# A change to a kernel

A Trainium2 kernel in Tile for eight cores. Each change is traced through the code before it is run; then its result is given, and at the end why.

## The inputs

From the reference program:

~~~python
D_MODEL = 1024
BATCH = 1
SEQ = 256
DEPTH = 2
MIX_A = 512
SGU_GROUPS = 4
SGU_DG = MIX_A // SGU_GROUPS
CHUNK = 128
N_Q_HEADS = 8
N_KV_HEADS = 2
HEAD_DIM = 64
GQ = N_Q_HEADS // N_KV_HEADS
MIX_B = N_Q_HEADS * HEAD_DIM
MIX_WIDTH = MIX_A + MIX_B
WINDOW = 128
BLOCK = 128
N_BUCKETS = 32
MAX_DISTANCE = 128
D_FF = 2816
IN_COLS = 2 * MIX_A + MIX_B + 2 * N_KV_HEADS * HEAD_DIM
EPS = 1e-6
NEG_INF = -1e30
kernel_name = "hybrid_sgu_swa_macaron_encoder"
_drawn_inputs = setup_float32
def setup_float32(seed: int = 0) -> dict:
    key = jax.random.key(0)
    ks = jax.random.split(key, 20)
    f = jnp.float32
    nrm = lambda k, shape, scale: jax.random.normal(k, shape, f) * scale
    gain = lambda k, shape: 1.0 + 0.05 * jax.random.normal(k, shape, f)
    return {
        "x": jax.random.normal(ks[0], (BATCH, SEQ, D_MODEL), f),
        "ffn1_norm": gain(ks[1], (DEPTH, D_MODEL)),
        "ffn1_w_in": nrm(ks[2], (DEPTH, D_MODEL, 2 * D_FF), D_MODEL ** -0.5),
        "ffn1_w_out": nrm(ks[3], (DEPTH, D_FF, D_MODEL), D_FF ** -0.5),
        "mix_norm": gain(ks[4], (DEPTH, D_MODEL)),
        "w_mix_in": nrm(ks[5], (DEPTH, D_MODEL, IN_COLS), D_MODEL ** -0.5),
        "sgu_norm": gain(ks[6], (DEPTH, MIX_A)),
        "sgu_w": nrm(ks[7], (DEPTH, SGU_GROUPS, CHUNK, CHUNK), 0.5 * CHUNK ** -0.5),
        "sgu_b": gain(ks[8], (DEPTH, SGU_GROUPS, CHUNK)),
        "q_norm": gain(ks[9], (DEPTH, HEAD_DIM)),
        "k_norm": gain(ks[10], (DEPTH, HEAD_DIM)),
        "sink": nrm(ks[11], (DEPTH, N_Q_HEADS), 0.5),
        "rel_bias": nrm(ks[12], (N_BUCKETS, N_Q_HEADS), 0.5),
        "w_mix_out": nrm(ks[13], (DEPTH, MIX_WIDTH, D_MODEL), MIX_WIDTH ** -0.5),
        "ffn2_norm": gain(ks[14], (DEPTH, D_MODEL)),
        "ffn2_w_in": nrm(ks[15], (DEPTH, D_MODEL, 2 * D_FF), D_MODEL ** -0.5),
        "ffn2_w_out": nrm(ks[16], (DEPTH, D_FF, D_MODEL), D_FF ** -0.5),
    }
def setup_float32(seed=0):
    import zlib
    import numpy as np
    out = dict(_drawn_inputs(seed))
    spreads = {}
    factors = {'sgu_norm': 3.929, 'q_norm': 8.0, 'k_norm': 8.0, 'sink': 8.0}
    for name, (base, spread) in spreads.items():
        noise = np.random.default_rng([zlib.crc32(name.encode()), seed]).standard_normal(out[name].shape)
        drawn = base * np.exp(spread * noise) if base else spread * noise
        out[name] = __import__('jax').numpy.asarray(drawn.astype(out[name].dtype))
    for name, factor in factors.items():
        out[name] = (out[name] * factor).astype(out[name].dtype)
    return out
def setup_inputs():
    return {k: jnp.asarray(v).astype(jnp.bfloat16) for k, v in setup_float32(0).items()}
~~~

## The kernel

This version passes the check below. Lines that stand in the diff are not repeated here, as marked.

~~~python
import math
import ml_dtypes
import numpy as np
from concourse import mybir
import concourse.bass as bass
BF = mybir.dt.bfloat16
HF = mybir.dt.float16
F32 = mybir.dt.float32
A = mybir.AluOpType
AF = mybir.ActivationFunctionType
AX = mybir.AxisListType
ET = mybir.EngineType
G8 = [list(range(8))]
ALL = ("core_a", "core_b", "hbm")
D = 1024
EPS = 1e-6
GC = math.sqrt(2.0 / math.pi)
def input_shard_spec():
    return {
        "ffn1_w_out": (None, ALL, None),
        "ffn2_w_out": (None, ALL, None),
        "mix_norm": (None, ALL),
        "ffn2_norm": (None, ALL),
        "sgu_norm": (None, ALL),
        "sgu_w": (None, ("core_a", "core_b"), None, None),
        "sgu_b": (None, ("core_a", "core_b"), None),
        "sink": (None, ALL),
        "rel_bias": (None, ALL),
    }
def _bucket(rel):
    nb, max_dist = 16, 128
    ret = (rel > 0).astype(np.int32) * nb
    n = np.abs(rel)
    me = nb // 2
    large = me + (np.log(np.maximum(n, 1).astype(np.float32) / me) / math.log(max_dist / me) * (nb - me)).astype(np.int32)
# ... lines 36 to 53 stand in the diff
    PE, V, S, P = nc.tensor, nc.vector, nc.scalar, nc.gpsimd
# ... lines 55 to 61 stand in the diff
        tc.sbuf_pool(name="sb", bufs=2) as sb,
# ... lines 63 to 77 stand in the diff
        gcol = wp.tile([128, 15], F32, name="gcol")
        wg, wu, wo = {}, {}, {}
        for l in range(2):
            for f in (1, 2):
                wg[f, l] = wp.tile([128, 8, 352], BF, name=f"wg{f}{l}")
                wu[f, l] = wp.tile([128, 8, 352], BF, name=f"wu{f}{l}")
# ... lines 84 to 166 stand in the diff
                    s = cc.sems[sem_i[0]]
                    sem_i[0] += 1
                    inc = cc.remote_dma_broadcast_einops(dst[:], src[:], remote_sem=s, rearrange="R p S f -> S p R f")
                    cc.wait_inc(s, inc, acquire=[dst[:]])
                def ag(dst, src, pat="R p f -> S p R f"):
                    s = cc.sems[sem_i[0]]
                    sem_i[0] += 1
                    inc = cc.remote_dma_broadcast_einops(dst[:], src[:], remote_sem=s, repeat=pat)
                    cc.wait_inc(s, inc, acquire=[dst[:]])
                xin, rows, invc = [None, None], [None, None], [None, None]
                xold, xg = [None, None], [None, None]
                xin0 = [wp.tile([128, 8, 128], HF, name=f"xin0{h}") for h in range(2)]
# ... lines 179 to 224 stand in the diff
                    pu = ps.tile([128, 2, 128], F32, name="pu", tag="u")
                    pu2 = ps.tile([128, 128], F32, name="pu2", tag="u2")
                    def mm(o, w, c):
                        for r in range(8):
                            PE.matmul(o, w[:, r, c[0] : c[1]], xi[:, r, :], start=(r == 0), stop=(r == 7))
                    mm(pg[:, 0, :], g_w, cols[0])
                    iv = invc[h] if rows[h] is None else stat_col(h, True)
                    mm(pg[:, 1, :], g_w, cols[1])
# ... lines 233 to 264 stand in the diff
                    o1 = ps.tile([128, 4, 128], F32, name="o1", tag="o1")
                    for k in range(3):
                        if last:
                            PE.matmul(o0[:].rearrange("p a b -> p (a b)"), hh[:, k, :], w[:, k, 0:512], start=(k == 0), stop=(k == 2))
                            PE.matmul(o1[:].rearrange("p a b -> p (a b)"), hh[:, k, :], w[:, k, 512:1024], start=(k == 0), stop=(k == 2))
                        else:
# ... lines 271 to 467 stand in the diff
                flush(1)
~~~

## The check

Each version is built for the chip and then run in the instruction-level simulator with its race detector on. The run must end, and the outputs must be finite and agree with the reference within bounds. A version can fail by a data race, a semaphore race, a deadlock, NaN or inf, wrong values, a read of memory that it has not written, or a refusal by the build. The simulator fills memory that was never written with NaN and refuses most reads of bytes that still belong to an earlier tile. Tile gives a tile its slot at its first write; tiles of one tag take their slots in the order in which the code first writes them, while other ready work may be reordered; a deadlock over slots is found when the kernel is built. The race detector takes semaphore waits and drains, with what follows from them, as order. Queue order serves between TensorE's matmuls and transposes, except in the row-tile case below; on another engine it does not order a compute instruction's write after an earlier compute instruction's read, whatever the distance. It also counts as data races, when nothing orders them, two engines on one PSUM bank and 32-partition quadrant, reads included; two matmuls from different row tiles of one tiling mode into one bank and quadrant; and two Pool instructions in which different Q7 cores both read or both write the same 16 partitions, the cores being counted from each operand's start partition. A wait on an engine's compute instruction covers its earlier compute instructions. Most reads of SBUF or PSUM bytes last written under another tensor's name are refused, padding included.

## Change 1, to the kernel above

~~~diff
--- before.py
+++ after.py
@@ -36,18 +36,12 @@
     large = np.minimum(large, nb - 1)
     return ret + np.where(n < me, n, large).astype(np.int32)
 def _consts():
-    c = np.zeros((128, 128 + 128 + 512 + 128), np.float32)
-    c[:, 0:128] = np.eye(128)
-    c[:, 128:256] = np.eye(128) * 0.25
+    c = np.zeros((33, 512), np.float32)
     t = np.arange(512) - 255
     b = _bucket(t)
     ok = np.abs(t) <= 128
     for i in range(512):
-        if ok[i]:
-            c[b[i], 256 + i] = 1.0
-        else:
-            c[32, 256 + i] = 1.0
-    c[:, 768:896] = 1.0
+        c[b[i] if ok[i] else 32, i] = 1.0
     return c.astype(ml_dtypes.bfloat16)
 def kernel(tc, ins, outs):
     nc = tc.nc
@@ -55,7 +49,6 @@
     x, out = ins["x"], outs[0]
     const_d = nc.inline_tensor(_consts(), name="k_consts")
     vskew = nc.dram_tensor("vskew", [128, 512], BF, kind="Internal")
-    NF = 5 * 4 * 2 + 10
     with (
         tc.sbuf_pool(name="wp", bufs=1) as wp,
         tc.sbuf_pool(name="rp", bufs=1) as rp,
@@ -63,15 +56,19 @@
         tc.psum_pool(name="ps", bufs=1) as ps,
     ):
         pid = nc.sync.partition_id()
-        ppid = nc.gpsimd.partition_id()
         NSTAGE = 6
         ra = [[rp.tile([128, 8, 128], HF, name=f"ra{s}{h}") for h in range(2)] for s in range(NSTAGE)]
         rg = [[rp.tile([128, 8, 128], HF if s < 5 else BF, name=f"rg{s}{h}") for h in range(2)] for s in range(NSTAGE)]
         rs = [[rp.tile([8, 128], BF, name=f"rs{s}{h}") for h in range(2)] for s in range(NSTAGE - 1)]
         shared = [t[:] for grp in (ra, rg, rs) for pr in grp for t in pr]
-        cst = wp.tile([128, 896], BF, name="cst")
-        ident, ident4 = cst[:, 0:128], cst[:, 128:256]
-        ones = cst[:, 768:896]
+        cst = wp.tile([33, 512], BF, name="cst")
+        ident = wp.tile([128, 128], BF, name="ident")
+        identh = wp.tile([128, 128], HF, name="identh")
+        idhalf = wp.tile([128, 128], HF, name="idhalf")
+        identf = wp.tile([128, 128], F32, name="identf")
+        ones = wp.tile([128, 1], BF, name="ones")
+        mhalf = wp.tile([128, 2], F32, name="mhalf")
+        tiny = wp.tile([128, 4], F32, name="tiny")
         xa = [wp.tile([128, 1024], BF, name=f"xa{h}") for h in range(2)]
         xo = [wp.tile([128, 128], BF, name=f"xo{h}") for h in range(2)]
         grow = wp.tile([15, 128], BF, name="grow")
@@ -84,83 +81,83 @@
                 wo[f, l] = wp.tile([128, 3, 1024], BF, name=f"wo{f}{l}")
         wm = [wp.tile([128, 8, 384], BF, name=f"wm{l}") for l in range(2)]
         wmo = [wp.tile([128, 1024], BF, name=f"wmo{l}") for l in range(2)]
-        wsn = [wp.tile([128, 128], BF, name=f"wsn{l}") for l in range(2)]
+        wsn = wp.tile([128, 2, 128], BF, name="wsn")
         wsT = [wp.tile([128, 128], BF, name=f"wsT{l}") for l in range(2)]
-        gq = [wp.tile([128, 64], BF, name=f"gq{l}") for l in range(2)]
-        gk = [wp.tile([128, 64], BF, name=f"gk{l}") for l in range(2)]
-        gs = [wp.tile([128, 64], BF, name=f"gs{l}") for l in range(2)]
+        gq = wp.tile([128, 2, 64], BF, name="gq")
+        gk = wp.tile([128, 2, 64], BF, name="gk")
+        gs = wp.tile([128, 2, 64], BF, name="gs")
+        gqk = wp.tile([128, 2, 64], F32, name="gqk")
         snk = wp.tile([128, 2], BF, name="snk")
+        nsnk = wp.tile([128, 2], F32, name="nsnk")
         relc = wp.tile([33, 1], BF, name="relc")
         bias = [wp.tile([128, 256], BF, name=f"bias{h}") for h in range(2)]
         vb16 = wp.tile([128, 512], BF, name="vb16")
         Stile = [[wp.tile([128, 257], F32, name=f"S{l}{h}") for h in range(2)] for l in range(2)]
-        def ld_gate(f, l):
+        wq = []
+        def dep(a, b):
+            tc.add_manual_dep(a.ins, b.ins.name, mybir.DependencyInfo(mybir.DependencyClass.Sync, mybir.DependencyReason.DATA), reason="pace")
+        def release(n, inst=None):
+            for _ in range(n):
+                if wq:
+                    i = wq.pop(0)()
+                    if inst is not None:
+                        dep(i, inst)
+        def ld_in(f, l):
             w = ins[f"ffn{f}_w_in"][l, :, :]
-            return [
-                nc.sync.dma_start(out=wg[f, l][:, 4 * c : 4 * c + 4, :], in_=w[512 * c : 512 * c + 512, bass.ds(pid * 352, 352)].rearrange("(r p) c -> p r c", p=128))
-                for c in range(2)
-            ]
-        def ld_up(f, l):
-            w = ins[f"ffn{f}_w_in"][l, :, :]
-            return [
-                nc.sync.dma_start(out=wu[f, l][:, 4 * c : 4 * c + 4, :], in_=w[512 * c : 512 * c + 512, bass.ds(pid * 352 + 2816, 352)].rearrange("(r p) c -> p r c", p=128))
-                for c in range(2)
-            ]
+            def one(t, o, c):
+                return lambda: nc.sync.dma_start(out=t[f, l][:, 4 * c : 4 * c + 4, :], in_=w[512 * c : 512 * c + 512, bass.ds(pid * 352 + o, 352)].rearrange("(r p) c -> p r c", p=128))
+            wq.extend([one(wg, 0, 0), one(wg, 0, 1), one(wu, 2816, 0), one(wu, 2816, 1)])
         def ld_out(f, l):
             w = ins[f"ffn{f}_w_out"][l, :, :]
-            return [
-                nc.sync.dma_start(out=wo[f, l][:, 0:2, :], in_=w[0:256, :].rearrange("(a p) d -> p a d", p=128)),
-                nc.sync.dma_start(out=wo[f, l][32:128, 2, :], in_=w[256:352, :]),
-            ]
+            wq.append(lambda: nc.sync.dma_start(out=wo[f, l][:, 0, :], in_=w[0:128, :]))
+            wq.append(lambda: nc.sync.dma_start(out=wo[f, l][:, 1, :], in_=w[128:256, :]))
+            wq.append(lambda: nc.sync.dma_start(out=wo[f, l][32:128, 2, :], in_=w[256:352, :]))
         def ld_mix(l):
             w = ins["w_mix_in"][l, :, :]
             offs = [1024 + 64 * pid, 1536 + 64 * (pid // 4), 1664 + 64 * (pid // 4), 64 * pid, 512 + 64 * pid, 576 + 64 * pid - 128 * (pid % 2)]
-            r = [
-                nc.sync.dma_start(out=wm[l][:, :, 64 * i : 64 * i + 64], in_=w[:, bass.ds(o, 64)].rearrange("(r p) c -> p r c", p=128))
-                for i, o in enumerate(offs)
-            ]
+            def one(i, o):
+                return lambda: nc.sync.dma_start(out=wm[l][:, :, 64 * i : 64 * i + 64], in_=w[:, bass.ds(o, 64)].rearrange("(r p) c -> p r c", p=128))
+            wq.extend(one(i, o) for i, o in enumerate(offs))
             v = ins["w_mix_out"][l, :, :]
-            r.append(nc.sync.dma_start(out=wmo[l][0:64, :], in_=v[bass.ds(64 * pid, 64), :]))
-            r.append(nc.sync.dma_start(out=wmo[l][64:128, :], in_=v[bass.ds(64 * pid + 512, 64), :]))
-            return r
+            wq.append(lambda: nc.sync.dma_start(out=wmo[l][0:64, :], in_=v[bass.ds(64 * pid, 64), :]))
+            wq.append(lambda: nc.sync.dma_start(out=wmo[l][64:128, :], in_=v[bass.ds(64 * pid + 512, 64), :]))
         with tc.manual_schedule(engines={ET.PE, ET.DVE, ET.Activation, ET.Pool, ET.SP}):
+            V.memset(tiny[:], 0.0)
+            S.activation(tiny[:, 1:2], tiny[:, 0:1], AF.Silu)
+            ld_in(1, 0)
+            ld_out(1, 0)
+            ld_mix(0)
+            for f, l in ((2, 0), (1, 1)):
+                ld_in(f, l)
+                ld_out(f, l)
+            ld_mix(1)
+            ld_in(2, 1)
+            ld_out(2, 1)
             nc.sync.dma_start(out=xa[0][:], in_=x[0, 0:128, :])
-            nc.scalar.dma_start(out=cst[:], in_=const_d[:, :])
-            nc.scalar.dma_start(out=grow[0:8, :], in_=ins["ffn1_norm"][0, :].rearrange("(s p) -> s p", p=128))
-            ld_gate(1, 0)
+            S.dma_start(out=grow[0:8, :], in_=ins["ffn1_norm"][0, :].rearrange("(s p) -> s p", p=128))
+            S.dma_start(out=cst[:], in_=const_d[:, :])
+            S.dma_start(out=relc[0:32, :], in_=ins["rel_bias"][:, :])
+            release(2)
             nc.sync.dma_start(out=xa[1][:], in_=x[0, 128:256, :])
-            ld_up(1, 0)
+            release(2)
             for h in range(2):
                 nc.sync.dma_start(out=xo[h][:], in_=x[0, 128 * h : 128 * h + 128, bass.ds(pid * 128, 128)])
-            ld_out(1, 0)
+            nc.sync.dma_start(out=grow[8:9, :], in_=ins["ffn1_norm"][1:2, bass.ds(pid * 128, 128)])
+            S.dma_start(out=grow[9:11, :], in_=ins["mix_norm"][:, :])
+            S.dma_start(out=grow[11:13, :], in_=ins["ffn2_norm"][:, :])
+            S.dma_start(out=grow[13:15, :], in_=ins["sgu_b"][:, 0, :])
+            release(3)
+            V.memset(ones[:], 1.0)
+            V.memset(mhalf[:], -0.5)
             for f in (1, 2):
                 for l in range(2):
-                    P.memset(wo[f, l][0:32, 2, :], 0.0)
-            P.dma_start(out=grow[8:9, :], in_=ins["mix_norm"][0:1, :])
-            P.dma_start(out=grow[9:10, :], in_=ins["ffn2_norm"][0:1, :])
-            P.dma_start(out=grow[10:11, :], in_=ins["ffn1_norm"][1:2, bass.ds(ppid * 128, 128)])
-            P.dma_start(out=grow[11:12, :], in_=ins["mix_norm"][1:2, :])
-            P.dma_start(out=grow[12:13, :], in_=ins["ffn2_norm"][1:2, :])
-            P.dma_start(out=grow[13:15, :], in_=ins["sgu_b"][:, 0, :])
-            ld_mix(0)
-            P.memset(relc[32:33, :], -1.0e30)
-            P.dma_start(out=relc[0:32, :], in_=ins["rel_bias"][:, :])
-            P.dma_start(out=snk[:], in_=ins["sink"].rearrange("l o -> o l").partition_broadcast(128).rearrange("p o l -> p (o l)"))
-            for l in range(2):
-                P.dma_start(out=gq[l][:], in_=ins["q_norm"][l : l + 1, :].partition_broadcast(128).rearrange("p o l -> p (o l)"))
-                P.dma_start(out=gk[l][:], in_=ins["k_norm"][l : l + 1, :].partition_broadcast(128).rearrange("p o l -> p (o l)"))
-                P.dma_start(out=gs[l][:], in_=ins["sgu_norm"][l : l + 1, :].partition_broadcast(128).rearrange("p o l -> p (o l)"))
-                nc.sync.dma_start(out=wsn[l][:], in_=ins["sgu_w"][l, 0, :, :])
-            ld_gate(2, 0)
-            ld_up(2, 0)
-            ld_out(2, 0)
-            ld_gate(1, 1)
-            ld_up(1, 1)
-            ld_out(1, 1)
-            ld_mix(1)
-            ld_gate(2, 1)
-            ld_up(2, 1)
-            ld_out(2, 1)
+                    V.memset(wo[f, l][0:32, 2, :], 0.0)
+            V.memset(relc[32:33, :], -1.0e30)
+            P.memset(identf[:], 0.0)
+            P.affine_select(out=identf[:], in_=identf[:], compare_op=A.not_equal, fill=1.0, base=0, pattern=[[-1, 128]], channel_multiplier=1)
+            V.tensor_copy(ident[:], identf[:])
+            V.tensor_copy(identh[:], identf[:])
+            V.tensor_scalar(out=idhalf[:], in0=identf[:], scalar1=0.5, scalar2=None, op0=A.mult)
             with tc.collective(replica_groups=G8, shared_outs=shared, sems=len(shared)) as cc:
                 sem_i = [0]
                 def a2a(dst, src):
@@ -179,46 +176,44 @@
                 def init_half(h):
                     pt = ps.tile([128, 8, 128], BF, name=f"pt{h}", tag=("o0", "o1")[h])
                     for r in range(8):
-                        PE.transpose(pt[:, r, :], xa[h][:, 128 * r : 128 * r + 128], ident)
+                        PE.transpose(pt[:, r, :], xa[h][:, 128 * r : 128 * r + 128], ident[:])
                     sq = sb.tile([128, 1024], BF, name="sq0", tag="sq0")
                     ss = sb.tile([128, 1], F32, name="ss0", tag=f"ss0{h}")
                     S.activation(sq[:], xa[h][:], AF.Square, accum_out=ss[:])
                     if h == 0:
                         pgc = ps.tile([128, 8], BF, name="pgc", tag="st")
-                        PE.transpose(pgc[:], grow[0:8, :], cst[0:8, 0:8])
+                        PE.transpose(pgc[:], grow[0:8, :], ident[0:8, 0:8])
                         V.tensor_copy(gcol[:, 0:8], pgc[:])
-                    V.tensor_tensor(out=xin0[h][:], in0=pt[:], in1=gcol[:, 0:8].unsqueeze(2).to_broadcast([128, 8, 128]), op=A.mult)
+                    for c in range(2):
+                        V.tensor_tensor(out=xin0[h][:, 4 * c : 4 * c + 4, :], in0=pt[:, 4 * c : 4 * c + 4, :], in1=gcol[:, 4 * c : 4 * c + 4].unsqueeze(2).to_broadcast([128, 4, 128]), op=A.mult)
                     var = sb.tile([128, 1], F32, name="var0", tag=f"var{h}")
                     V.tensor_scalar(out=var[:], in0=ss[:], scalar1=1.0 / D, scalar2=EPS, op0=A.mult, op1=A.add)
                     iv = sb.tile([128, 1], HF, name="iv0", tag=f"iv{h}")
-                    P.tensor_tensor(out=iv[:], in0=var[:], in1=mhalf[:], op=A.pow)
+                    P.tensor_tensor(out=iv[:], in0=var[:], in1=mhalf[:, 0:1], op=A.pow)
                     invc[h] = iv
                     xin[h] = xin0[h]
                 def init_old(h):
                     px = ps.tile([128, 128], BF, name="px", tag="red")
-                    PE.transpose(px[:], xo[h][:], ident)
+                    PE.transpose(px[:], xo[h][:], ident[:])
                     xold[h] = sb.tile([128, 128], F32, name=f"xold{h}", tag=f"xold{h}")
                     V.tensor_copy(xold[h][:], px[:])
                     xg[h] = sb.tile([128, 128], F32, name=f"xg{h}", tag=f"xg{h}")
-                    V.tensor_scalar(out=xg[h][:], in0=px[:], scalar1=gcol[:, 8:9], scalar2=None, op0=A.mult)
-                mhalf = wp.tile([128, 4], F32, name="mhalf")
-                V.memset(mhalf[:], -0.5)
-                mhalf1 = mhalf
-                mhalf = mhalf[:, 0:1]
-                pend = [None, None]
+                    V.tensor_scalar(out=xg[h][:], in0=px[:], scalar1=gcol[:, 9:10], scalar2=None, op0=A.mult)
+                pend = [[], []]
+                NEXT = {9: 11, 11: 8, 8: 10, 10: 12}
                 def stat_col(h, bf):
                     pst = ps.tile([128, 1], F32, name="pst", tag="st")
-                    PE.matmul(pst[:], rows[h][:], ones[0:8, 0:1], start=True, stop=True)
+                    PE.matmul(pst[:], rows[h][:], ones[0:8, :], start=True, stop=True)
                     var = sb.tile([128, 1], F32, name="var", tag=f"var{h}")
                     V.tensor_scalar(out=var[:], in0=pst[:], scalar1=1.0 / D, scalar2=EPS, op0=A.mult, op1=A.add)
                     iv = sb.tile([128, 1], HF if bf else F32, name="iv", tag=f"iv{h}{bf}")
-                    P.tensor_tensor(out=iv[:], in0=var[:], in1=mhalf, op=A.pow)
+                    P.tensor_tensor(out=iv[:], in0=var[:], in1=mhalf[:, 0:1], op=A.pow)
                     return iv
-                def flush(h):
-                    if pend[h] is not None:
-                        f, pend[h] = pend[h], None
-                        f()
-                def ffn_in(h, f, l, hook):
+                def flush(h, n=9):
+                    for _ in range(n):
+                        if pend[h]:
+                            pend[h].pop(0)()
+                def ffn_in(h, f, l):
                     xi, g_w, u_w = xin[h], wg[f, l], wu[f, l]
                     cols = [(0, 128), (128, 256), (224, 352)]
                     pg = ps.tile([128, 3, 128], F32, name="pg", tag="g")
@@ -233,32 +228,28 @@
                     mm(pg[:, 2, :], g_w, cols[2])
                     mm(pu[:, 0, :], u_w, cols[0])
                     pbc = ps.tile([128, 128], F32, name="pbc", tag="st")
-                    PE.matmul(pbc[:], iv[:].to_broadcast([128, 128]), ident, start=True, stop=True)
+                    PE.matmul(pbc[:], iv[:].to_broadcast([128, 128]), identh[:], start=True, stop=True)
                     ibc = sb.tile([128, 128], HF, name="ibc", tag=f"ibc{h}")
                     S.activation(ibc[:], pbc[:], AF.Copy)
                     mm(pu[:, 1, :], u_w, cols[1])
-                    if hook:
-                        hook()
                     mm(pu2[:], u_w, cols[2])
                     gg = sb.tile([128, 3, 128], HF, name="gg", tag="gg")
                     V.tensor_tensor(out=gg[:], in0=pg[:], in1=ibc[:].unsqueeze(1).to_broadcast([128, 3, 128]), op=A.mult)
-                    th = sb.tile([128, 3, 128], HF, name="th", tag="th")
-                    S.activation(th[:], gg[:], AF.Tanh, scale=0.5)
+                    sl = sb.tile([128, 3, 128], HF, name="sl", tag="sl")
+                    S.activation(sl[:], gg[:], AF.Silu)
                     uu = sb.tile([128, 3, 128], HF, name="uu", tag="uu")
                     V.tensor_tensor(out=uu[:, 0:2, :], in0=pu[:], in1=ibc[:].unsqueeze(1).to_broadcast([128, 2, 128]), op=A.mult)
-                    aa = sb.tile([128, 3, 128], HF, name="aa", tag="aa")
-                    V.scalar_tensor_tensor(out=aa[:], in0=th[:], scalar=1.0, in1=gg[:], op0=A.add, op1=A.mult)
+                    V.tensor_tensor(out=uu[:, 2, :], in0=pu2[:], in1=ibc[:], op=A.mult)
                     hh = sb.tile([128, 3, 128], HF, name="hh", tag="hh")
-                    V.tensor_tensor(out=hh[:, 0:2, :], in0=aa[:, 0:2, :], in1=uu[:, 0:2, :], op=A.mult)
-                    V.tensor_tensor(out=uu[:, 2, :], in0=pu2[:], in1=ibc[:], op=A.mult)
-                    V.tensor_tensor(out=hh[:, 2, :], in0=aa[:, 2, :], in1=uu[:, 2, :], op=A.mult)
+                    V.tensor_tensor(out=hh[:], in0=sl[:], in1=uu[:], op=A.mult)
                     return hh
-                def evac_send(h, st, o0, o1):
+                def evac_send(h, st, o0, o1, n1):
                     po = sb.tile([128, 8, 128], HF, name="po", tag=f"po{h}")
-                    S.activation(po[:, 0:4, :], o0[:], AF.Copy)
-                    V.tensor_copy(po[:, 4:8, :], o1[:])
+                    V.tensor_copy(po[:, 0:4, :], o0[:])
+                    ev = S.activation(po[:, 4:8, :], o1[:], AF.Copy)
                     a2a(ra[st][h], po)
-                def ffn_out(h, f, l, st, last):
+                    release(n1, ev)
+                def ffn_out(h, f, l, st, last, mid=None):
                     hh = hhs[h]
                     w = wo[f, l]
                     o0 = ps.tile([128, 4, 128], F32, name="o0", tag="o0")
@@ -271,197 +262,223 @@
                             for d in range(8):
                                 o = (o0, o1)[d // 4]
                                 PE.matmul(o[:, d % 4, :], w[:, k, 128 * d : 128 * d + 128], hh[:, k, :], start=(k == 0 and d % 4 == 0), stop=(k == 2 and d % 4 == 3))
-                    evac_send(h, st, o0, o1)
+                        if k == 1 and mid:
+                            mid()
+                    evac_send(h, st, o0, o1, 2)
                 def reduce_to_next(h, st, idn, gi):
-                    def run():
+                    box = []
+                    def part1():
                         red = ps.tile([128, 128], F32, name="red", tag="red")
                         for s in range(8):
-                            PE.matmul(red[:], idn, ra[st][h][:, s, :], start=(s == 0), stop=(s == 7))
+                            PE.matmul(red[:], idn[:], ra[st][h][:, s, :], start=(s == 0), stop=(s == 7))
                         xs = sb.tile([128, 128], HF, name="xs", tag=f"xs{h}")
-                        V.scalar_tensor_tensor(out=xs[:], in0=red[:], scalar=gcol[:, gi : gi + 1], in1=xg[h][:], op0=A.mult, op1=A.add)
+                        ev = V.scalar_tensor_tensor(out=xs[:], in0=red[:], scalar=gcol[:, gi : gi + 1], in1=xg[h][:], op0=A.mult, op1=A.add)
                         ag(rg[st][h], xs)
+                        release(1, ev)
                         xn = sb.tile([128, 128], F32, name="xn", tag=f"xold{h}")
                         V.tensor_tensor(out=xn[:], in0=red[:], in1=xold[h][:], op=A.add)
                         sq = sb.tile([128, 128], BF, name="sq", tag=f"sq{h}")
                         S.activation(sq[:], xn[:], AF.Square)
+                        box.append((xn, sq))
+                    def part2():
+                        xn, sq = box[0]
                         prow = ps.tile([1, 128], F32, name="prow", tag="st")
-                        PE.matmul(prow[:], ones[:, 0:1], sq[:], start=True, stop=True)
+                        PE.matmul(prow[:], ones[:], sq[:], start=True, stop=True)
                         row = sb.tile([1, 128], BF, name="row", tag=f"row{h}")
                         S.activation(row[:], prow[:], AF.Copy)
                         ag(rs[st][h], row, "R p f -> S (R p) f")
                         xold[h] = xn
-                        if gi < 12:
+                        if gi != 12:
+                            ng = NEXT[gi]
                             xg[h] = sb.tile([128, 128], F32, name="xgn", tag=f"xg{h}")
-                            V.tensor_scalar(out=xg[h][:], in0=xn[:], scalar1=gcol[:, gi + 1 : gi + 2], scalar2=None, op0=A.mult)
+                            S.activation(xg[h][:], xn[:], AF.Copy, scale=gcol[:, ng : ng + 1])
                         else:
                             pxt = ps.tile([128, 128], F32, name="pxt", tag="red")
                             PE.transpose(pxt[:], xn[:], identf[:])
                             xg[h] = sb.tile([128, 128], F32, name="xT", tag=f"xg{h}")
                             V.tensor_copy(xg[h][:], pxt[:])
                         xin[h], rows[h] = rg[st][h], rs[st][h]
-                    return run
+                    return [part1, part2]
                 def reduce_final(h, st):
                     def run():
                         red = ps.tile([128, 128], F32, name="red", tag="red")
                         for s in range(8):
-                            PE.matmul(red[:], ident4, ra[st][h][:, s, :], start=(s == 0), stop=(s == 7))
+                            PE.matmul(red[:], idhalf[:], ra[st][h][:, s, :], start=(s == 0), stop=(s == 7))
                         xs = sb.tile([128, 128], BF, name="xs", tag=f"xsf{h}")
                         V.tensor_tensor(out=xs[:], in0=red[:], in1=xg[h][:], op=A.add)
                         ag(rg[st][h], xs)
                         nc.sync.dma_start(out=out[0, 128 * h : 128 * h + 128, :], in_=rg[st][h][:].rearrange("p a b -> p (a b)"))
-                    return run
+                    return [run]
                 hhs = [None, None]
-                def do_ffn(f, l, st, gi, last=False):
+                def do_ffn(f, l, st, gi, last=False, between=None):
                     for h in range(2):
                         flush(h)
-                        hhs[h] = ffn_in(h, f, l, lambda: flush(1 - h))
-                        ffn_out(h, f, l, st, last)
-                        pend[h] = reduce_final(h, st) if last else reduce_to_next(h, st, ident4, gi)
+                        hhs[h] = ffn_in(h, f, l)
+                        flush(1 - h, 1)
+                        ffn_out(h, f, l, st, last, lambda: flush(1 - h))
+                        if between and h == 0:
+                            between()
+                        pend[h] = reduce_final(h, st) if last else reduce_to_next(h, st, idhalf, gi)
                 def do_mix(l, st, gi):
-                    pp, qkT, vbt, yy, cat = [None] * 2, [None] * 2, [None] * 2, [None] * 2, [None] * 2
-                    rr = [None] * 2
+                    pp, qkT, vbt, zz, yy, catT, rr, kqp = ([None] * 2 for _ in range(8))
+                    S.activation(tiny[:, 1:2], tiny[:, 0:1], AF.Exp)
                     def m1(h):
-                        pin = ps.tile([128, 384], F32, name="pin", tag="g")
-                        iv = None
+                        pa = ps.tile([128, 192], F32, name="pina", tag="g")
+                        pz = ps.tile([128, 192], F32, name="pinz", tag="u2")
                         for r in range(8):
-                            PE.matmul(pin[:], xin[h][:, r, :], wm[l][:, r, :], start=(r == 0), stop=(r == 7))
-                            if r == 3:
-                                iv = stat_col(h, False)
-                        pr = sb.tile([128, 384], F32, name="pr", tag=f"pr{h}")
-                        S.activation(pr[:], pin[:], AF.Copy, scale=iv[:])
-                        pp[h] = pr
-                        cat[h] = sb.tile([128, 128], HF, name="cat", tag=f"cat{h}")
-                    def qk(h):
+                            PE.matmul(pa[:], xin[h][:, r, :], wm[l][:, r, 0:192], start=(r == 0), stop=(r == 7))
+                        iv = stat_col(h, False)
+                        for r in range(8):
+                            PE.matmul(pz[:], xin[h][:, r, :], wm[l][:, r, 192:384], start=(r == 0), stop=(r == 7))
+                        pp[h] = sb.tile([128, 192], F32, name="pr", tag=f"pr{h}")
+                        S.activation(pp[h][:], pa[:], AF.Copy, scale=iv[:])
+                        zz[h] = sb.tile([128, 192], F32, name="zz", tag=f"zz{h}")
+                        ev = S.activation(zz[h][:], pz[:], AF.Copy, scale=iv[:])
+                        if h == 1:
+                            release(5, ev)
+                        catT[h] = sb.tile([128, 128], HF, name="catT", tag=f"catT{h}")
+                    def qk1(h):
                         pr = pp[h]
                         ssq = sb.tile([128, 3], F32, name="ssq", tag=f"ssq{h}")
                         rr[h] = (ssq, sb.tile([128, 3], F32, name="rrr", tag=f"rrr{h}"))
                         junk = sb.tile([128, 128], BF, name="junk", tag="junk")
-                        for i in range(2):
+                        for i in (1, 0):
                             a = pr[:, 64 * i : 64 * i + 64]
                             V.scalar_tensor_tensor(out=junk[:, 0:64], in0=a, scalar=1.0, in1=a, op0=A.mult, op1=A.mult, accum_out=ssq[:, i : i + 1])
                         V.tensor_scalar(out=ssq[:, 0:2], in0=ssq[:, 0:2], scalar1=1.0 / 64, scalar2=EPS, op0=A.mult, op1=A.add)
-                        P.tensor_tensor(out=rr[h][1][:, 0:2], in0=ssq[:, 0:2], in1=mhalf1[:, 0:2], op=A.pow)
+                        P.tensor_tensor(out=rr[h][1][:, 0:2], in0=ssq[:, 0:2], in1=mhalf[:, 0:2], op=A.pow)
                         vbt[h] = sb.tile([128, 64], HF, name="vbt", tag=f"vbt{h}")
                         V.tensor_copy(vbt[h][:], pr[:, 128:192])
+                    def qk2(h):
+                        pr = pp[h]
                         qkn = sb.tile([128, 128], HF, name="qkn", tag=f"qkn{h}")
-                        V.scalar_tensor_tensor(out=qkn[:, 64:128], in0=pr[:, 64:128], scalar=rr[h][1][:, 1:2], in1=gk[l][:], op0=A.mult, op1=A.mult)
-                        V.scalar_tensor_tensor(out=qkn[:, 0:64], in0=pr[:, 0:64], scalar=rr[h][1][:, 0:1], in1=gq[l][:], op0=A.mult, op1=A.mult)
+                        S.activation(qkn[:, 0:64], pr[:, 0:64], AF.Copy, scale=rr[h][1][:, 0:1])
+                        V.scalar_tensor_tensor(out=qkn[:, 64:128], in0=pr[:, 64:128], scalar=rr[h][1][:, 1:2], in1=gqk[:, l, :], op0=A.mult, op1=A.mult)
                         pT = ps.tile([64, 2, 128], HF, name="pqkT", tag="u")
+                        PE.transpose(pT[:, 0, :], qkn[:, 0:64], identh[:])
                         PE.transpose(pT[:, 1, :], qkn[:, 64:128], identh[:])
-                        PE.transpose(pT[:, 0, :], qkn[:, 0:64], identh[:])
                         qkT[h] = sb.tile([64, 2, 128], HF, name="qkT", tag=f"qkT{h}")
                         V.tensor_copy(qkT[h][:], pT[:])
-                    def sgu(h):
-                        pr = pp[h]
-                        z = pr[:, 192:384]
+                    def sgu1(h):
                         z2 = sb.tile([128, 192], F32, name="z2", tag="z2")
-                        S.activation(z2[:], z, AF.Square)
+                        S.activation(z2[:], zz[h][:], AF.Square)
                         V.tensor_scalar(out=z2[:], in0=z2[:], scalar1=0.044715, scalar2=1.0, op0=A.mult, op1=A.add)
-                        V.tensor_tensor(out=z2[:], in0=z2[:], in1=z, op=A.mult)
+                        V.tensor_tensor(out=z2[:], in0=z2[:], in1=zz[h][:], op=A.mult)
                         tz = sb.tile([128, 192], F32, name="tz", tag="tz")
                         S.activation(tz[:], z2[:], AF.Tanh, scale=GC)
-                        y = sb.tile([128, 192], F32, name="y", tag="y")
-                        V.scalar_tensor_tensor(out=y[:], in0=tz[:], scalar=1.0, in1=z, op0=A.add, op1=A.mult)
+                        yy[h] = tz
+                    def sgu2(h):
+                        y = sb.tile([128, 192], F32, name="y", tag=f"y{h}")
+                        V.scalar_tensor_tensor(out=y[:], in0=yy[h][:], scalar=1.0, in1=zz[h][:], op0=A.add, op1=A.mult)
+                        yy[h] = y
                         ssq, rv = rr[h]
                         junk = sb.tile([128, 128], BF, name="junk", tag="junk")
                         V.scalar_tensor_tensor(out=junk[:], in0=y[:, 64:192], scalar=1.0, in1=y[:, 64:192], op0=A.mult, op1=A.mult, accum_out=ssq[:, 2:3])
                         V.tensor_scalar(out=ssq[:, 2:3], in0=ssq[:, 2:3], scalar1=1.0 / 128, scalar2=4 * EPS, op0=A.mult, op1=A.add)
-                        P.tensor_tensor(out=rv[:, 2:3], in0=ssq[:, 2:3], in1=mhalf, op=A.pow)
+                        P.tensor_tensor(out=rv[:, 2:3], in0=ssq[:, 2:3], in1=mhalf[:, 0:1], op=A.pow)
+                    def sgu3(h):
+                        y, rv = yy[h], rr[h][1]
                         vn = sb.tile([128, 64], HF, name="vn", tag="vn")
-                        V.scalar_tensor_tensor(out=vn[:], in0=y[:, 64:128], scalar=rv[:, 2:3], in1=gs[l][:], op0=A.mult, op1=A.mult)
+                        V.scalar_tensor_tensor(out=vn[:], in0=y[:, 64:128], scalar=rv[:, 2:3], in1=gs[:, l, :], op0=A.mult, op1=A.mult)
                         psg = ps.tile([128, 64], F32, name="psg", tag="st")
                         PE.matmul(psg[:], wsT[l][:], vn[:], start=True, stop=True)
-                        V.scalar_tensor_tensor(out=cat[h][:, 0:64], in0=psg[:], scalar=gcol[:, 13 + l : 14 + l], in1=y[:, 0:64], op0=A.add, op1=A.mult)
-                    pexp, rden = [None] * 2, [None] * 2
+                        cs = sb.tile([128, 64], HF, name="cs", tag="cs")
+                        V.scalar_tensor_tensor(out=cs[:], in0=psg[:], scalar=gcol[:, 13 + l : 14 + l], in1=y[:, 0:64], op0=A.add, op1=A.mult)
+                        pcs = ps.tile([64, 128], HF, name="pcs", tag="st")
+                        PE.transpose(pcs[:], cs[:], identh[:])
+                        V.tensor_copy(catT[h][0:64, :], pcs[:])
+                    pexp, den = [None] * 2, [None] * 2
                     def att_s(h):
-                        psc = ps.tile([128, 256], F32, name="psc", tag="u2")
+                        psc = ps.tile([128, 256], F32, name="psc", tag=("g", "u2")[h])
                         for b in range(2):
                             PE.matmul(psc[:, 128 * b : 128 * b + 128], qkT[h][:, 0, :], qkT[b][:, 1, :], start=True, stop=True)
                         St = Stile[l][h]
-                        V.tensor_tensor(out=St[:, 0:256], in0=psc[:], in1=bias[h][:], op=A.add)
                         nm = sb.tile([128, 1], F32, name="nm", tag=f"nm{h}")
-                        V.tensor_reduce(out=nm[:], in_=St[:], axis=AX.X, op=A.max, negate=True)
+                        V.tensor_tensor_reduce(out=St[:, 0:256], in0=psc[:], in1=bias[h][:], op0=A.add, op1=A.min, scale=1.0, scalar=nsnk[:, l : l + 1], accum_out=nm[:])
                         pexp[h] = sb.tile([128, 257], HF, name="pexp", tag=f"pexp{h}")
-                        den = sb.tile([128, 1], F32, name="den", tag=f"den{h}")
-                        S.activation(pexp[h][:], St[:], AF.Exp, bias=nm[:], accum_out=den[:])
-                        rden[h] = sb.tile([128, 1], F32, name="rden", tag=f"rden{h}")
-                        V.reciprocal(rden[h][:], den[:])
+                        den[h] = sb.tile([128, 1], F32, name="den", tag=f"den{h}")
+                        S.activation(pexp[h][:], St[:], AF.Exp, bias=nm[:], scale=-1.0, accum_out=den[h][:])
                     def att_o(h):
+                        rden = sb.tile([128, 1], F32, name="rden", tag=f"rden{h}")
+                        V.reciprocal(rden[:], den[h][:])
+                        pn = sb.tile([128, 256], HF, name="pn", tag=f"pn{h}")
+                        V.tensor_scalar(out=pn[:], in0=pexp[h][:, 0:256], scalar1=rden[:], scalar2=None, op0=A.mult)
                         ppT = ps.tile([128, 2, 128], HF, name="ppT", tag="u")
                         for b in range(2):
-                            PE.transpose(ppT[:, b, :], pexp[h][:, 128 * b : 128 * b + 128], identh[:])
-                        pT = sb.tile([128, 2, 128], HF, name="pT", tag="pT")
+                            PE.transpose(ppT[:, b, :], pn[:, 128 * b : 128 * b + 128], identh[:])
+                        pT = sb.tile([128, 2, 128], HF, name="pT", tag=f"pT{h}")
                         S.activation(pT[:], ppT[:], AF.Copy)
-                        po = ps.tile([128, 64], F32, name="pao", tag="st")
+                        po = ps.tile([128, 128], F32, name="pao", tag="red")
                         for b in range(2):
-                            PE.matmul(po[:], pT[:, b, :], vbt[b][:], start=(b == 0), stop=(b == 1))
-                        V.tensor_scalar(out=cat[h][:, 64:128], in0=po[:], scalar1=rden[h][:], scalar2=None, op0=A.mult)
+                            PE.matmul(po[64:128, :], vbt[b][:], pT[:, b, :], start=(b == 0), stop=(b == 1))
+                        V.tensor_copy(catT[h][64:128, :], po[64:128, :])
                     def mout(h):
-                        pc = ps.tile([128, 128], HF, name="pc", tag="st")
-                        PE.transpose(pc[:], cat[h][:], identh[:])
-                        cT = sb.tile([128, 128], HF, name="cT", tag="cT")
-                        V.tensor_copy(cT[:], pc[:])
                         o0 = ps.tile([128, 4, 128], F32, name="o0", tag="o0")
                         o1 = ps.tile([128, 4, 128], F32, name="o1", tag="o1")
                         for d in range(8):
                             o = (o0, o1)[d // 4]
-                            PE.matmul(o[:, d % 4, :], wmo[l][:, 128 * d : 128 * d + 128], cT[:], start=True, stop=True)
-                        evac_send(h, st, o0, o1)
+                            PE.matmul(o[:, d % 4, :], wmo[l][:, 128 * d : 128 * d + 128], catT[h][:], start=True, stop=True)
+                        evac_send(h, st, o0, o1, 1)
                     flush(0)
                     m1(0)
-                    qk(0)
+                    qk1(0)
+                    flush(1, 1)
+                    sgu1(0)
+                    qk2(0)
                     flush(1)
-                    sgu(0)
+                    sgu2(0)
                     m1(1)
-                    qk(1)
+                    sgu3(0)
+                    qk1(1)
+                    sgu1(1)
+                    qk2(1)
                     att_s(0)
-                    sgu(1)
+                    att_s(1)
+                    sgu2(1)
                     att_o(0)
+                    sgu3(1)
                     mout(0)
-                    att_s(1)
                     att_o(1)
                     mout(1)
+                    S.activation(tiny[:, 1:2], tiny[:, 0:1], AF.Silu)
                     for h in range(2):
-                        pend[h] = reduce_to_next(h, st, ident, gi)
+                        pend[h] = reduce_to_next(h, st, identh, gi)
                 def setup_small():
+                    S.dma_start(out=gq[:], in_=ins["q_norm"][:, :].partition_broadcast(128))
+                    S.dma_start(out=gk[:], in_=ins["k_norm"][:, :].partition_broadcast(128))
+                    S.dma_start(out=gs[:], in_=ins["sgu_norm"][:, :].partition_broadcast(128))
+                    S.dma_start(out=snk[:], in_=ins["sink"].rearrange("l o -> o l").partition_broadcast(128).rearrange("p o l -> p (o l)"))
+                    S.dma_start(out=wsn[:], in_=ins["sgu_w"][:, 0, :, :].rearrange("l p q -> p l q"))
                     pgc = ps.tile([128, 15], BF, name="pgc2", tag="st")
-                    PE.transpose(pgc[:], grow[:], cst[0:15, 0:15])
+                    PE.transpose(pgc[:], grow[:], ident[0:15, 0:15])
                     V.tensor_copy(gcol[:, 8:13], pgc[:, 8:13])
                     V.tensor_scalar(out=gcol[:, 13:15], in0=pgc[:, 13:15], scalar1=0.5, scalar2=None, op0=A.mult)
                     init_old(0)
                     init_old(1)
+                    pv = ps.tile([128, 512], F32, name="pv", tag="red")
+                    PE.matmul(pv[:], relc[:].to_broadcast([33, 128]), cst[:], start=True, stop=True)
+                    V.tensor_scalar(out=vb16[:], in0=pv[:], scalar1=-1.0, scalar2=None, op0=A.mult)
+                    nc.sync.dma_start(out=vskew[:, :], in_=vb16[:])
+                    for h in range(2):
+                        nc.sync.dma_start(out=bias[h][:], in_=bass.AP(vskew, 255 - 128 * h, [[511, 128], [1, 256]]))
                 def setup_mix():
-                    pv = ps.tile([128, 512], F32, name="pv", tag="red")
-                    PE.matmul(pv[:], relc[:].to_broadcast([33, 128]), cst[0:33, 256:768], start=True, stop=True)
-                    V.tensor_copy(vb16[:], pv[:])
-                    w = nc.sync.dma_start(out=vskew[:, :], in_=vb16[:])
-                    for h in range(2):
-                        src = bass.AP(vskew, 255 - 128 * h, [[511, 128], [1, 256]])
-                        nc.sync.dma_start(out=bias[h][:], in_=src)
                     for l in range(2):
                         pw = ps.tile([128, 128], BF, name="pw", tag="st")
-                        PE.transpose(pw[:], wsn[l][:], ident)
+                        PE.transpose(pw[:], wsn[:, l, :], ident[:])
                         V.tensor_scalar(out=wsT[l][:], in0=pw[:], scalar1=0.5, scalar2=None, op0=A.mult)
-                        V.tensor_scalar(out=gq[l][:], in0=gq[l][:], scalar1=0.125, scalar2=None, op0=A.mult)
+                    V.tensor_scalar(out=nsnk[:], in0=snk[:], scalar1=-1.0, scalar2=None, op0=A.mult)
+                    V.scalar_tensor_tensor(out=gqk[:], in0=gq[:], scalar=-0.125, in1=gk[:], op0=A.mult, op1=A.mult)
+                    for l in range(2):
                         for h in range(2):
-                            V.tensor_copy(Stile[l][h][:, 256:257], snk[:, l : l + 1])
-                identf = wp.tile([128, 128], F32, name="identf")
-                identh = wp.tile([128, 128], HF, name="identh")
+                            V.tensor_copy(Stile[l][h][:, 256:257], nsnk[:, l : l + 1])
                 init_half(0)
-                V.tensor_copy(identf[:], ident)
-                V.tensor_copy(identh[:], ident)
                 init_half(1)
-                hhs[0] = ffn_in(0, 1, 0, None)
-                ffn_out(0, 1, 0, 0, False)
-                setup_small()
-                pend[0] = reduce_to_next(0, 0, ident4, 8)
-                hhs[1] = ffn_in(1, 1, 0, lambda: flush(0))
-                ffn_out(1, 1, 0, 0, False)
-                pend[1] = reduce_to_next(1, 0, ident4, 8)
+                release(8)
+                do_ffn(1, 0, 0, 9, between=setup_small)
                 setup_mix()
-                do_mix(0, 1, 9)
-                do_ffn(2, 0, 2, 10)
-                do_ffn(1, 1, 3, 11)
+                do_mix(0, 1, 11)
+                do_ffn(2, 0, 2, 8)
+                do_ffn(1, 1, 3, 10)
                 do_mix(1, 4, 12)
                 do_ffn(2, 1, 5, 0, last=True)
                 flush(0)
~~~

### Trace

1. Hunks in order.
- `_consts`: now [33, 512], only the bias one-hot table.
- Kernel head: `NF` and `ppid` go. `cst` shrinks; `ident`, `identh`, `idhalf`, `identf`, `ones`, `mhalf`, `tiny` become tiles.
- Weights: loaders push lambdas into `wq`; `release(n, inst)` issues them on SP. `wsn`, `gq`, `gk`, `gs` are merged over layers; `gqk`, `nsnk` are new.
- Start: `grow` rows are reordered, memsets move to VectorE, the identity is built on Pool.
- Init/statistics: `gcol[:, 9:10]`, `NEXT`, and `pend` as lists.
- FFN: Silu replaces the tanh form; evacuations swap engines; a `mid` hook is added.
- Reduce: split into `part1` and `part2`.
- Mix: split projection, negated scores, `tensor_tensor_reduce`, transposed attention output, new PSUM tags.
- Setup and main order change.

2. Does `_consts` still fit its reader? `PE.matmul(pv[:], relc[:].to_broadcast([33, 128]), cst[:])` has K=33, M=128, N=512 fp32, one full bank. Row 32 of `relc` comes from `V.memset(relc[32:33, :], -1.0e30)`, rows 0–31 from the DMA. All 33 rows have a writer.

3. Identity: `P.memset(identf, 0)`, then `affine_select` with p − j, keeping where not equal to 0 and filling 1.0. That gives the diagonal. Both Pool instructions start at partition 0, so each core meets its own partitions, and Tile sees the shared tile. VectorE then copies to `ident`, `identh`, and 0.5× to `idhalf`, before the first transpose in code.

4. Is every weight load issued before its use? Queue lengths: ffn 4+3=7, mix 8. Cumulative ends: ffn1/0 7, mix0 15, ffn2/0 22, ffn1/1 29, mix1 37, ffn2/1 44.
- Start: 2+2+3=7, then `release(8)` gives 15.
- First FFN: `evac_send` h0 17, `part1` h0 18, `evac_send` h1 20.
- Mix 0: `part1` h1 21, `m1(1)` 26, two `mout` 28. ffn2/0 needs 22.
- ffn2/0: 29, 30, 32, 33, 35. ffn1/1 needs 29.
- ffn1/1: 36, 38, 39, 41. mix1 needs 37.
- Mix 1: 42, then five requested with two left, 44. ffn2/1 needs 44.
Each bound is met; ffn2/1 is the tightest, met inside mix 1.

5. Could `dep(i, inst)` close a cycle? The DMA is the from-instruction and the evacuation the target, an edge to an earlier instruction. SP then waits for a ScalarE or VectorE instruction traced before it, which needs only earlier SP work. Every edge points backwards in code, so no cycle forms.

6. `grow` order: 8 is ffn1 layer 1, 9–10 mix, 11–12 ffn2, 13–14 the SGU bias. The sequence needed is mix0, ffn2/0, ffn1/1, mix1, ffn2/1, i.e. 9, 11, 8, 10, 12. `NEXT = {9: 11, 11: 8, 8: 10, 10: 12}` agrees, and so do the `gi` arguments. `pid` is an SP register and is used only on SP.

7. When do the pending parts run? First FFN: h=0 finds empty lists; `between` sets `gcol[:, 8:15]`, `xold`, `xg`; then `pend[0]` is filled. At h=1 `flush(0, 1)` runs `part1`, `mid` runs `part2`. Mix 0: `flush(1, 1)` then `flush(1)` sets `xin[1]` before `m1(1)`. In ffn2/0 `flush(0)` sets `xin[0]`, and `mid` sets `xin[1]` before `ffn_in(1)`. In the last FFN `flush(0, 1)` takes the single `run`, and final flushes finish. No stale `xin` is read. The semaphores number 12 a2a + 12 + 10 gathers = 34 = `len(shared)`.

8. PSUM tags are st, o0, o1, red, g, u, u2: seven banks. With one buffer each, it is enough that a new tile's first write follows the old tile's last access in code. In mix: `pina` g and `pinz` u2 are read at the end of `m1`; `psc` takes g for h=0 and u2 for h=1 after `m1(1)`; `pqkT` then `ppT` share u; `pao` takes red after `part1` of half 1. In `ffn_out` the `mid` hook uses red and st while o0 and o1 are open. No tag is re-taken early, so no slot cycle.

9. SBUF tags with two slots: `tz` is read by `sgu2(0)` before `sgu1(1)`. `xn` shares `xold{h}` with exactly one older live tile. `box` carries `sq{h}` from part 1 to part 2. These hold.

10. Numbers in the FFN: the old (tanh(g/2)+1)·g equals 2·silu(g), reduced with 0.25. Now silu with 0.5. Equal. `uu` gets both slices before `hh`.

11. Softmax sign: `gqk` = −0.125·gq·gk multiplies only k, so `psc` is minus the score. `vb16` is minus the bias, +1e30 where masked. `St` = −S. The reduction with min seeded from `nsnk` gives −max(S, sink). `AF.Exp` with `scale=-1.0, bias=nm` gives exp(S − max), and column 256, holding −sink, gives the sink term. The masked entries go to 0. The operands are one PSUM tensor, one SBUF tensor and a [128,1] pointer scalar, within the Trainium skill's limit of one PSUM tensor input to VectorE. The Trainium skill does not say how the builder treats this seed form; the code reads as an initial value.

12. Attention output: `po[64:128, :]` = `vbt[b]` transposed times `pT`, M=64 at column 64, K=128. A start at 64 is an allowed column tile. Only those partitions are read, into `catT[64:128]`; `pcs` fills rows 0–63. The two cover `wmo`'s row order. Normalization by `rden` moves before the transpose, per query partition, so it is right.

13. DRAM: `vskew` is written then read by two SP DMAs. The skill requires a completion wait for that; Tile, which supplies all semaphores, sees the tensor on both. Lowest index for h=1, p=127 is 127·511+127 = 127·512, the row's start; in range.

14. Space is close, so in bytes per partition, padded to 32. rp: 24576+24576+2560=51712. wp: constants 2400, x and gains 4928, weights 86016, merged small ones 2400, bias/vb16/Stile 6272, `xin0` 4096: 106112. sb, one buffer: init and statistics 192, `sq0` 2048 (the tag that `sq` of half 0 shares), xold/xg 2048, iv 128, ibc 512, gg/sl/uu/hh 3072, po 4096, xs/sq1/row/xsf 1792, pr/zz 3072, catT 512, ssq/rrr 128, junk/vbt 512, qkn/qkT 1536, z2/tz/y 3072, vn/cs 256, nm/den/rden 192, pexp 1088, pn/pT 2048: 26304, doubled 52608. Total 210432 against about 208 KiB. It fits with about 2,400 to spare.

15. Remaining legality: `tiny[:, 0:1]` is memset before Silu reads it; Silu is a listed function; Pool touches no PSUM; `idhalf`/`identh` match the fp16 `ra` and `iv`. o0 and o1 are evacuated by different engines from different banks.

16. Weighing: no certain fault was found. The riskiest new access is the seeded `tensor_tensor_reduce` in `att_s`, closed by `V.tensor_scalar(out=nsnk[:], ...)` in `setup_mix` and the negated sign chain; next is the space margin of about 2,400 bytes, where a refusal would be the failure. The forecast is that the version passes.

Verdict before the run: it passes the check (chance of passing: 77 in 100).

### Result

The version passed the check.

## Why change 1 passed

A near version read memory that it had not written, or went out of bounds:

~~~text
concourse.bass_interp.WorkerFailure: Worker process crashed during simulation: 1 (exit code 1), 2 (exit code 1), 3 (exit code 1), 4 (exit code 1), 5 (exit code 1), 6 (exit code 1), 7 (exit code 1), 8 (exit code 1)
Worker 1 raised RuntimeError: Attempt to read data for sbuf tensor wo21_167 (id: 65) accessed memory that's partially uninitialized
(The other workers' errors are in this exception's `raised`, and on stderr.)
~~~

From that version to this one:

~~~diff
--- before.py
+++ after.py
@@ -334,5 +334,7 @@
                         S.activation(pp[h][:], pa[:], AF.Copy, scale=iv[:])
                         zz[h] = sb.tile([128, 192], F32, name="zz", tag=f"zz{h}")
-                        S.activation(zz[h][:], pz[:], AF.Copy, scale=iv[:])
+                        ev = S.activation(zz[h][:], pz[:], AF.Copy, scale=iv[:])
+                        if h == 1:
+                            release(5, ev)
                         catT[h] = sb.tile([128, 128], HF, name="catT", tag=f"catT{h}")
                     def qk1(h):
@@ -417,5 +419,5 @@
                             o = (o0, o1)[d // 4]
                             PE.matmul(o[:, d % 4, :], wmo[l][:, 128 * d : 128 * d + 128], catT[h][:], start=True, stop=True)
-                        evac_send(h, st, o0, o1, 2)
+                        evac_send(h, st, o0, o1, 1)
                     flush(0)
                     m1(0)
@@ -472,5 +474,5 @@
                 init_half(0)
                 init_half(1)
-                release(6)
+                release(8)
                 do_ffn(1, 0, 0, 9, between=setup_small)
                 setup_mix()
~~~

The new pacing queue is where the near version broke: a weight load exists only once some `release` pops it from `wq`, so every pop must come before the weight's reader. The 44 queued loads end at 7, 15, 22, 29, 37 and 44. This version has issued 15 after `release(8)`, 28 after mix 0, 35 after `do_ffn(2, 0, ...)`, 41 after `do_ffn(1, 1, ...)`. In mix 1 `flush(1, 1)` makes 42 and `release(5, ev)` takes the last two, before `do_ffn(2, 1, ...)`.

The near version starts with `release(6)`, has no release in `m1`, and pops two per `mout`. It stands at 13 before the first FFN, 18 after it, 23 after mix 0, 30, 36, then 41 after mix 1. The last FFN adds 42 by `flush(0)` and 43 by `flush(1 - h, 1)`. Load 44 is `wo[f, l][32:128, 2, :]` of layer 1's second FFN, popped only by the `evac_send` after the matmuls that read it. The message names `wo21`, partially uninitialized: chunks 0 and 1 and the memset rows 0 to 31 were written. The rule comes from the message and the code: bytes that a matmul reads need an issued write before the read.

On a chip. No chip run of this version is shown, and a pass in the simulator leaves that open.

The trace in hindsight. The forecast was right. Step 4 decided it: its pop counts recompute to 7, 15, 20, 28, 35, 41 and 44, and it named ffn2/1 as the tightest. Step 14's total recomputes to 210432, leaving about 2,400, and the result settles that it fits. The pass also shows that the build takes the `nsnk` seed of `tensor_tensor_reduce`, step 11's open doubt, and that the outputs agree with it. It does not prove that the seed enters the minimum: barring overflow, the softmax is the same whatever value `nm` shifts every column by, the sink's included. Step 16 ranked that seed as the riskiest place, while the near version failed on the release count, which step 4 had already closed for this version.

To carry over. When loads are moved into a queue released in pieces, count the releases in code order against each weight's last load, and check that the final load is popped before the first reader, not by a release that follows it.
